# A change to a kernel

A Trainium2 kernel in raw Bass. Each change is traced through the code before it is run; then its result is given, and at the end why.

## The inputs

From the reference program:

~~~python
D_MODEL = 1024
BATCH = 1
SEQ = 1024
DEPTH = 1
GRID_W = 64
CTX_LEN = 256
N_MIXERS = 4
D_MIX = D_MODEL
D_GROUP = D_MIX // N_MIXERS
CHUNK = 64
SHORT_CONV = 3
N_DIR = 2
EPS = 1e-6
N_MOD = 6
GLA_HEADS = 4
GLA_DK = D_GROUP // (2 * GLA_HEADS)
GLA_DV = D_GROUP // GLA_HEADS
GLA_RANK = 16
GLA_TAU = 16.0
HY_ORDER = 2
HY_EMB = 33
HY_BANDS = (HY_EMB - 1) // 2
HY_FILTER_HIDDEN = 64
HY_DECAY_TARGET = 1e-2
HY_FAST_DECAY = 0.3
HY_SLOW_DECAY = 1.5
MB_HEADS = 4
MB_HEADDIM = D_GROUP // MB_HEADS
MB_STATE = 128
MB_GROUPS = 2
MB_CONV_CH = D_GROUP + 2 * MB_GROUPS * MB_STATE
DN_HEADS = 4
DN_DK = D_GROUP // DN_HEADS
DN_DV = D_GROUP // DN_HEADS
N_EXPERTS = 16
EC_CAPACITY = 2
D_EXPERT = 1024
GLA_COLS = 2 * GLA_HEADS * GLA_DK + 2 * D_GROUP + N_DIR * GLA_RANK
HY_COLS = (HY_ORDER + 1) * D_GROUP
MB_COLS = D_GROUP + MB_CONV_CH + N_DIR * MB_HEADS
DN_COLS = 4 * D_GROUP + 2 * N_DIR * DN_HEADS
D_IN_PROJ = GLA_COLS + HY_COLS + MB_COLS + DN_COLS
F32 = jnp.float32
~~~

The reference program's inputs, by name, type and shape:

~~~text
x: float32 [1, 1024, 1024]
c: float32 [1, 1024]
ctx: float32 [1, 256, 1024]
c_ctx: float32 [1024]
w_mod: float32 [1, 1024, 6144]
b_mod: float32 [1, 6144]
norm_g: float32 [1, 4, 1024]
w_in: float32 [1, 1024, 3640]
w_out: float32 [1, 1024, 1024]
gla_w2: float32 [1, 2, 16, 128]
gla_b: float32 [1, 2, 128]
gla_norm: float32 [1, 256]
hy_conv_w: float32 [1, 3, 768]
hy_conv_b: float32 [1, 768]
hy_w1: float32 [1, 33, 64]
hy_b1: float32 [1, 64]
hy_w2: float32 [1, 64, 64]
hy_b2: float32 [1, 64]
hy_w3: float32 [1, 64, 64]
hy_b3: float32 [1, 64]
hy_w4: float32 [1, 64, 1024]
hy_freq: float32 [1, 3, 64]
hy_d: float32 [1, 2, 256]
mb_conv_w: float32 [1, 3, 768]
mb_conv_b: float32 [1, 768]
mb_a_log: float32 [1, 2, 4]
mb_dt_bias: float32 [1, 2, 4]
mb_d: float32 [1, 4]
mb_norm: float32 [1, 256]
dn_conv_w: float32 [1, 3, 768]
dn_a_log: float32 [1, 2, 4]
dn_dt_bias: float32 [1, 2, 4]
dn_norm: float32 [1, 256]
moe_router: float32 [1, 1024, 16]
moe_w_gate: float32 [1, 16, 1024, 1024]
moe_w_up: float32 [1, 16, 1024, 1024]
moe_w_down: float32 [1, 16, 1024, 1024]
~~~

## The kernel

This version passes the check below. Parts that the changes do not touch are left out, as marked.

~~~python
import math
from collections import namedtuple
from contextlib import contextmanager
import numpy as np
import concourse.bass as bass
from concourse import mybir
F32 = mybir.dt.float32
F32R = mybir.dt.float32r
U32 = mybir.dt.uint32
ACT = mybir.ActivationFunctionType
ALU = mybir.AluOpType
AX = mybir.AxisListType
P = 128
D = 1024
# ... lines 15 to 32 left out
NE = 16
# ... lines 34 to 74 left out
        offs, at = {}, 0
# ... lines 76 to 81 left out
HT = HALF // P
# ... lines 83 to 108 left out
    def __init__(self, nc, at, end=SBUF_END):
        self.nc, self.at, self.end = nc, at, end
# ... lines 111 to 126 left out
def Stage(nc, name, sems):
    if len(SPENT) > SPENT_MAX:
        nc.clear_and_free_semaphores(list(SPENT))
        nc.all_engine_barrier()
        SPENT.clear()
    named = {}
    for n in sems.split():
        n, _, ring = n.partition("*")
        got = [nc.alloc_semaphore(f"{name}_{n}{i}") for i in range(int(ring or 1))]
        SPENT.extend(got)
        named[n] = got if ring else got[0]
    with nc.Block() as block:
        yield namedtuple("Signals", ["block", *named])(block, *named.values())
# ... lines 140 to 142 left out
def modulate(nc, S, A):
    with Stage(nc, "mod", f"cond silu_c tabs params rows_in padded x_in*{XB} w_in*8 ss rt xs_done tr evac_a evac_v prod "
                          "row_a row_v cols_done pcols_t m1 chain") as s:
# ... lines 146 to 243 left out
        def _(dve):
            ch = Chain(dve, s.chain)
# ... lines 246 to 292 left out
        def _(pe):
# ... lines 294 to 304 left out
            for i in range(8):
                pe.wait_ge(s.w_in[i], 16)
                j = i // 4
                for n in range(2):
                    for kk in range(PIECE_K):
                        k = PIECE_K * (i % 4) + kk
                        g = 32 * (k % 4)
                        last = nc.tensor.matmul(S.ps[g:g + 32, 2 + 2 * j + n, :], pad[:, k, :],
                                                wm[i][:, kk, n * 512:(n + 1) * 512], start=(k < 4), stop=(k >= 4),
# ... lines 314 to 332 left out
def project_conv(nc, S, A, name, blocks, plan, ctx=True, side=None):
# ... lines 334 to 336 left out
    lat = [not ctx or bool(b.get("latents")) for b in blocks]
    mine = [[c for c in range(NC) if not (lat[i] and chunks[c][0] < CTX)] for i in range(len(blocks))]
    base = [sum(len(m) for m in mine[:i]) for i in range(len(blocks) + 1)]
    lo = [LAT_AT if x else CTX_AT for x in lat]
    with Stage(nc, name, "zeroed prod evac centre conv_ch conv_done tok_t tok_e cm_done "
# ... lines 342 to 345 left out
        NB = len(blocks)
        toks = [i for i, b in enumerate(blocks) if b["tok"] is not None]
        groups = {i: ((2, 6), (6, 10)) if lat[i] else ((0, 2), (2, 6), (6, 10)) for i in toks}
        turned = {i: sum(len(groups[j]) for j in toks if j < i) for i in toks}
# ... lines 350 to 353 left out
        def dst(i):
            return blocks[i]["cm"] if blocks[i]["cm"] is not None else out[i % 2][:, :]
        @s.block.gpsimd
        def _(pool):
# ... lines 358 to 361 left out
            last.then_inc(s.zeroed, 1)
        def to_tokens(pe, i):
            b = blocks[i]
# ... lines 365 to 379 left out
        def _(pe):
            pe.wait_ge(S.w_ready, S.w_count)
            for i, b in enumerate(blocks):
                for c in mine[i]:
                    t0, n = chunks[c]
                    if i >= 2 and base[i - 2] + sum(x <= c for x in mine[i - 2]):
                        pe.wait_ge(s.evac, base[i - 2] + sum(x <= c for x in mine[i - 2]))
# ... lines 387 to 390 left out
                if i >= 1 and blocks[i - 1]["tok"] is not None:
# ... lines 392 to 394 left out
            if blocks[NB - 1]["tok"] is not None:
                to_tokens(pe, NB - 1)
        @s.block.scalar
        def _(act):
            act.wait_ge(s.zeroed, 1)
            def finish(i):
                b = blocks[i]
                act.wait_ge(s.conv_done, i + 1)
                if i >= 2 and blocks[i - 2]["tok"] is not None and blocks[i - 2]["cm"] is None:
# ... lines 404 to 410 left out
            for i, b in enumerate(blocks):
# ... lines 412 to 442 left out
        def _(dve):
            ch = Chain(dve, s.conv_ch)
            def copy_tokens(i):
                b = blocks[i]
                for g, (t0, t1) in enumerate(groups[i]):
# ... lines 448 to 451 left out
                    nc.vector.tensor_copy(b["tok"][:, t0 - a0:t1 - a0, :], src[:, :, b.get("sub", 0):P]
                                          ).then_inc(s.tok_e, 1)
            for i, b in enumerate(blocks):
                if i >= 1 and blocks[i - 1]["tok"] is not None:
# ... lines 456 to 466 left out
            if blocks[NB - 1]["tok"] is not None:
# ... lines 468 to 483 left out
def head_norm(nc, S, name, o, gate, norm_w, gate_first, block0, plan, colmajor, extra=None, loads=None):
    with Stage(nc, name, "sil weighed sq red rt chain tr cp") as s:
# ... lines 486 to 488 left out
        st = plan.take(name + "_stat", [P, 3, n])
# ... lines 490 to 495 left out
        def _(act):
# ... lines 497 to 500 left out
            for i in range(4):
                act.wait_ge(s.tr, i + 1)
                kb, half = i // 2, i % 2
                if colmajor:
                    d = S.yT[:, block0 + kb, :].rearrange("p (r w) -> p w r", w=GRID_W)
                    d = d[:, half * 32:half * 32 + 32, :]
                    src = S.ps[:, i % 2, :].rearrange("p (w r) -> p w r", r=GRID_H)
                else:
                    d = S.yT[:, block0 + kb, half * 512:half * 512 + 512]
# ... lines 510 to 512 left out
        def _(dve):
            ch = Chain(dve, s.chain)
# ... lines 515 to 536 left out
        def _(pe):
            pe.wait_ge(s.sq, 1)
            for i in range(4):
                kb, half = i // 2, i % 2
                if i >= 2:
                    pe.wait_ge(s.cp, i - 1)
                for t in range(4):
                    last = nc.tensor.transpose(S.ps[:, i % 2, t * P:(t + 1) * P],
                                               o[:, half * 4 + t, kb * P:(kb + 1) * P], S.t("ident"))
# ... lines 546 to 550 left out
def gla(nc, S, A):
    plan = Plan(nc, S.stage_at)
    v = plan.take("gla_v", [P, T, DG])
    og = plan.take("gla_og", [P, LT, DG])
# ... lines 555 to 564 left out
    with Stage(nc, "gla_p", "tabs ones w2 w2_in prod evac tp tp_out z e1 e2 abs_done chain wm_in*4 mod_in g_one added "
# ... lines 566 to 577 left out
        for t in range(T):
            jobs.append((t, 256, 512 if t >= CT else 256))
            dsts.append([(v[:, t, :], 0, DG)] + ([(og[:, t - CT, :], DG, DG)] if t >= CT else []))
        @s.block.sync
        def _(sp):
# ... lines 583 to 600 left out
            sp.dma_start(A["rows"], mrow[:, 0, :]).then_inc(s.rows_st, 16)
# ... lines 602 to 652 left out
        def _(act):
# ... lines 654 to 676 left out
            rows = S.ps[:, 6:8, 0:320].rearrange("p b (t c) -> p b t c", c=64)
            nc.scalar.activation(S.dn_raw[:, :, :].rearrange("p (b t) c -> p b t c", b=2), rows[:, :, :, 32:48], ACT.Copy)
            dtf = S.dt[:, :, :, :].rearrange("p (b t) d h -> p b t (d h)", b=2)
            nc.scalar.activation(dtf, rows[:, :, :, 0:8], ACT.Copy).then_inc(s.g_out, 1)
# ... lines 681 to 689 left out
        def _(dve):
            ch = Chain(dve, s.chain)
# ... lines 692 to 715 left out
    plan.at = mark
    with Stage(nc, "gla_s", "cum exps prep_v prep_p attn masked o kv s_use s_ch o_out chain") as s:
# ... lines 718 to 727 left out
        U = units()
        N = len(U)
# ... lines 730 to 733 left out
        def _(pe):
            for n in range(N + 2):
                if n < N:
# ... lines 737 to 743 left out
                if 1 <= n <= N:
# ... lines 745 to 773 left out
        def _(act):
            for n in range(N):
# ... lines 776 to 787 left out
        def _(pool):
            for n in range(N):
# ... lines 790 to 800 left out
        def _(dve):
            ch = Chain(dve, s.chain)
# ... lines 803 to 838 left out
            for n in range(N + 3):
                if NX <= n - 3:
                    take(n - 3)
                if NX <= n < N:
                    prep(n)
                if 1 <= n <= N:
# ... lines 845 to 847 left out
    plan.at = mark
    head_norm(nc, S, "gla_n", o, og, S.gla_norm, False, 0, plan, False)
# ... lines 850 to 907 left out
def mamba(nc, S, A):
# ... lines 909 to 922 left out
    blocks = []
    for b in range(6):
        cm = None if b < 2 else (bT if b < 4 else cT)[:, b % 2, :]
        tok = (xt if b < 2 else bt)[:, :, (b % 2) * P:(b % 2 + 1) * P] if b < 4 else None
        blocks.append(dict(col=256 + b * P, tap=24 + b, step=6, bias=42 + b, silu=True, colmajor=True, cm=cm, tok=tok,
                           latents=b >= 4))
    for b in range(2):
        blocks.append(dict(col=b * P, tap=66, step=1, bias=None, silu=False, colmajor=True, cm=None,
                           tok=z[:, :, b * P:(b + 1) * P], latents=True))
    project_conv(nc, S, A, "mb_c", blocks, Plan(nc, small), side=gates)
    plan.at = mark
    with Stage(nc, "mb_s", "rows rel seg cb at xdt xde y y_out st s_new chain") as s:
# ... lines 935 to 940 left out
        U = units()
        N = len(U)
# ... lines 943 to 946 left out
        def _(pe):
            for n in range(N + 2):
                if NX <= n < N:
# ... lines 950 to 957 left out
                    last.then_inc(s.rows, 1)
# ... lines 959 to 962 left out
                if 1 <= n <= N:
# ... lines 964 to 988 left out
        def _(act):
            for n in range(NX, N):
                act.wait_ge(s.rel, n + 1 - NX)
                nc.scalar.activation(sg[n % 2][:, :, :], sg[n % 2][:, :, :], ACT.Exp).then_inc(s.seg, 1)
        @s.block.gpsimd
        def _(pool):
            for n in range(N):
                _, st, d, t = U[n]
                if n >= NX + 3:
                    pool.wait_ge(s.y, n - 2 - NX)
                if n >= 3:
                    pool.wait_ge(s.st, n - 2)
                nc.gpsimd.tensor_tensor(xd[n % 3][:, :].rearrange("p (h v) -> p h v", v=HV),
                                        xt[:, t, :].rearrange("p (h v) -> p h v", v=HV),
                                        dt[:, t, d, :].unsqueeze(2).to_broadcast([P, HEADS, HV]), ALU.mult
                                        ).then_inc(s.xdt, 1)
                pool.wait_ge(s.xdt, n + 1)
                nc.gpsimd.tensor_tensor(xe[n % 3][:, :].rearrange("p (h v) -> p h v", v=HV),
                                        xd[n % 3][:, :].rearrange("p (h v) -> p h v", v=HV),
                                        eu[:, 1, d, t * HEADS:(t + 1) * HEADS].unsqueeze(2).to_broadcast([P, HEADS, HV]),
                                        ALU.mult).then_inc(s.xde, 1)
        @s.block.vector
        def _(dve):
            ch = Chain(dve, s.chain)
            for d in range(2):
                ch(nc.vector.memset(St[d][:, :], 0.0))
            def front(n):
                _, st, d, t = U[n]
                dve.wait_ge(s.rows, n + 1 - NX)
                if n >= NX + 2:
                    dve.wait_ge(s.at, n - 1 - NX)
                for h in range(HEADS):
                    c = t * HEADS + h
                    last = nc.vector.scalar_tensor_tensor(sg[n % 2][:, h, :], S.ps[:, n % 2, h * P:(h + 1) * P],
                                                          cu[:, 0, d, c:c + 1], S.t("neg_" + "fb"[d]),
                                                          ALU.subtract, ALU.add)
                last.then_inc(s.rel, 1)
            def scores(n):
                dve.wait_ge(s.seg, n + 1 - NX)
                dve.wait_ge(s.cb, n + 1 - NX)
                if n >= NX + 2:
                    dve.wait_ge(s.y, n - 1 - NX)
                nc.vector.tensor_tensor(am[n % 2][:, :, :].rearrange("p (g r) c -> p g r c", g=2),
                                        sg[n % 2][:, :, :].rearrange("p (g r) c -> p g r c", g=2),
                                        S.ps[:, 2 + n % 2, 0:DG].rearrange("p (g c) -> p g c", g=2).unsqueeze(2)
                                        .to_broadcast([P, 2, 2, P]), ALU.mult).then_inc(s.at, 1)
            def tail(m):
                _, st, d, t = U[m]
                cols = slice(t * HEADS, (t + 1) * HEADS)
                if m >= NX:
                    dve.wait_ge(s.y, m + 1 - NX)
                    ch(nc.vector.tensor_tensor(yo[m % 2][:, :].rearrange("p (h v) -> p h v", v=HV),
                                               S.ps[:, 4 + m % 2, DG:2 * DG].rearrange("p (h v) -> p h v", v=HV),
                                               eu[:, 0, d, cols].unsqueeze(2).to_broadcast([P, HEADS, HV]), ALU.mult))
                    if not st < T - st + 1:
                        dve.wait_ge(s.y_out, 2 * (T + 1 - st) + (1 - d) + 1 - NX)
                        ch(nc.vector.tensor_tensor(yo[m % 2][:, :], yo[m % 2][:, :], o[:, t - CT, :], ALU.add))
                    nc.vector.tensor_tensor(o[:, t - CT, :], yo[m % 2][:, :], S.ps[:, 4 + m % 2, 0:DG], ALU.add
                                            ).then_inc(s.y_out, 1)
                sd = St[d][:, :].rearrange("p (h v) -> p h v", v=HV)
                ch(nc.vector.tensor_tensor(sd, sd, eu[:, 2, d, cols].unsqueeze(2).to_broadcast([P, HEADS, HV]), ALU.mult))
                dve.wait_ge(s.st, m + 1)
                nc.vector.tensor_tensor(St[d][:, :], St[d][:, :], S.ps[:, 6 + m % 2, 0:DG], ALU.add
                                        ).then_inc(s.s_new, 1)
            for n in range(N + 3):
                if n >= 3:
                    tail(n - 3)
                if NX <= n - 1 < N:
                    scores(n - 1)
                if NX <= n < N:
                    front(n)
    plan.at = mark
    def skip(dve, ch):
        xl = xt[:, CT:T, :]
        for h in range(HEADS):
            hs = slice(h * HV, (h + 1) * HV)
            ch(nc.vector.scalar_tensor_tensor(o[:, :, hs], xl[:, :, hs], S.mb_d[:, h:h + 1], o[:, :, hs],
# ... lines 1066 to 1072 stand in the diff
    return x[:, t, d, :].unsqueeze(2).to_broadcast([P, HEADS, HV])
def deltanet(nc, S, A):
    plan = Plan(nc, S.stage_at)
    vt = plan.take("dn_v", [P, T, DG])
    kt = plan.take("dn_k", [P, T, DG])
    o = plan.take("dn_o", [P, LT, DG])
    work_at = plan.at
    kT = plan.take("dn_kT", [P, 2, TOK])
    qT = plan.take("dn_qT", [P, 2, SEQ])
    og = plan.take("dn_og", [P, LT, DG])
    ga = plan.take("dn_g", [P, T, 2, HEADS])
    be = plan.take("dn_beta", [P, T, 2, HEADS])
    bec = plan.take("dn_beta_cum", [P, T, 2, HEADS])
    cu = plan.take("dn_cum", [P, 3, 2, T * HEADS])
    eu = plan.take("dn_cum_exp", [P, 3, 2, T * HEADS])
    dec = plan.take("dn_state_decay", [P, 2, T, 2])
    mark = plan.at
    qt = nc.alloc_sbuf_tensor_at("dn_q", [P, LT, DG], F32, offset=work_at - LT * DG * 4)
    blocks = []
    for b in range(6):
        tok = (qt, kt, vt)[b // 2][:, :, (b % 2) * P:(b % 2 + 1) * P]
        blocks.append(dict(col=b * P, tap=48 + b, step=6, bias=None, silu=True, colmajor=False, cm=None, tok=tok,
                           latents=b < 2))
    project_conv(nc, S, A, "dn_c", blocks, Plan(nc, work_at))
    gates_and_norms(nc, S, A, qt, kt, qT, kT, S.dn_raw, ga, be, bec, cu, eu, dec, og, Plan(nc, mark))
    low = Plan(nc, S.yT_at + 2 * SEQ * 4)
    bl = low.take("dn_block_l", [P, DB, DB])
    bd = low.take("dn_block_inv", [P, DB, DB])
    low = Plan(nc, S.yT_at + 6 * SEQ * 4, S.hT_at)
    bu = low.take("dn_block_u", [P, DB, DB])
    btmp = low.take("dn_block_tmp", [P, DB * DB])
    ring = Plan(nc, S.stage_at - KD * WCOLS * 4, S.stage_at)
    MT, AT, B1, B2 = [[ring.take(f"dn_{n}{i}", [P, HEADS, P]) for i in range(4)] for n in ("mT", "attnT", "diag", "diagT")]
    mt_in = [nc.alloc_semaphore(f"dn_mt_in{i}") for i in range(4)]
    bd_in = [nc.alloc_semaphore(f"dn_bd_in{i}") for i in range(4)]
    at_in = [nc.alloc_semaphore(f"dn_at_in{i}") for i in range(4)]
    ma_st = [nc.alloc_semaphore(f"dn_ma_st{i}") for i in range(DN_RING)]
    g_in = nc.alloc_semaphore("dn_gather")
# ... lines 1111 to 1121 stand in the diff
            q = blocks_at(st, d) + 4 * h
            ap = bass.AP(tensor=A["dn_ma"].tensor, offset=n * P * 1024 + h * P,
# ... lines 1124 to 1148 stand in the diff
            sp.dma_start(B1[i][c, :, c], ap).then_inc(bd_in[i], 16)
    def load_mt(sp, st):
        for d in range(2):
            i = 2 * d + st % 2
            sp.dma_start(flat(MT[i]), A["dn_ma"][2 * st + d, :, 0:512]).then_inc(mt_in[i], 16)
    def load_attn(sp, st):
        for d in range(2):
            i = 2 * d + st % 2
            sp.dma_start(flat(AT[i]), A["dn_ma"][2 * st + d, :, 512:1024]).then_inc(at_in[i], 16)
    def clear(ops, ch):
        ch(ops.memset(bd[:, :, :], 0.0))
        return ops.memset(bd[:, :, :].rearrange("q r c -> q (r c)")[:, 0:DB * DB:DB + 1], 1.0)
    def take_blocks(ops):
        ops.tensor_copy(bl[64:P, :, :], bu[64:P, :, :])
        return ops.tensor_copy(bl[0:64, :, :], bu[0:64, :, :].rearrange("q r c -> q c r"))
    def substitute(ops, ch):
        for j in range(DB - 1):
            i, c = DB - 1 - j, j + 1
            t = btmp[:, 0:i * c].rearrange("q (i c) -> q i c", c=c)
            ch(ops.tensor_tensor(t, bl[:, j + 1:DB, j:j + 1].to_broadcast([P, i, c]),
                                 bd[:, j:j + 1, 0:c].to_broadcast([P, i, c]), ALU.mult))
            last = ops.tensor_tensor(bd[:, j + 1:DB, 0:c], bd[:, j + 1:DB, 0:c], t, ALU.subtract)
            if j < DB - 2:
# ... lines 1172 to 1178 stand in the diff
        MA = [plan.take(f"dn_ma{i}", [P, 2, HEADS, P]) for i in range(DN_RING)]
        def load(eng, n):
            _, st, d, t = U[n]
            rows = A["dn_cum"][(d * T + t) * HEADS:(d * T + t + 1) * HEADS, :].rearrange("h c -> (h c)")
            eng.dma_start(flat(R[n % 5]), rows.partition_broadcast(P)).then_inc(s.r_in[n % 5], 16)
        @s.block.sync
        def _(sp):
            def store(n):
                b = n % DN_RING
                sp.wait_ge(s.mt, n + 1)
                if n < NX:
                    sp.dma_start(A["dn_ma"][n, :, 0:512], MA[b][:, 0, :, :].rearrange("p h c -> p (h c)")
                                 ).then_inc(ma_st[b], 16)
                    return
                sp.wait_ge(s.at, lat(n))
                sp.dma_start(A["dn_ma"][n], MA[b][:, :, :, :].rearrange("p a h c -> p (a h c)")).then_inc(ma_st[b], 16)
            def blocks(n):
                sp.wait_ge(s.mt, n + 1)
# ... lines 1197 to 1213 stand in the diff
            for st in range(2):
                load_mt(sp, st)
            sp.wait_ge(s.taken, 1)
            collect(sp, 1)
# ... lines 1218 to 1226 stand in the diff
                if n < HEAD + 2:
                    pe.wait_ge(s.kb, n + 1)
                else:
                    pe.wait_ge(s.kb_v, n - HEAD - 1)
                if n >= 1:
                    if n - 1 < HEAD:
                        pe.wait_ge(s.kbc, n)
                    else:
                        pe.wait_ge(s.kbc_a, n - HEAD)
                for p in range(2):
                    last = nc.tensor.transpose(S.ps[:, 6, p * P:(p + 1) * P], Kb[n % 2][:, p * P:(p + 1) * P], S.t("ident"))
                last.then_inc(s.kbt, 1)
            def gate(t):
                if t > OG_AHEAD:
                    pe.wait_ge(s.og_out, t - OG_AHEAD)
                for k in range(KD):
                    last = nc.tensor.matmul(S.ps[:, 7, 0:DG], S.hT[:, k, (CT + t) * P:(CT + t + 1) * P],
                                            S.w[:, k, 768:768 + DG], start=(k == 0), stop=(k == KD - 1))
                last.then_inc(s.og, 1)
            gate(OG_AHEAD)
            turn(0)
            for n in range(N):
                _, st, d, t = U[n]
                ts_ = slice(t * P, (t + 1) * P)
                if n < HEAD:
                    pe.wait_ge(s.kbc, n + 1)
                else:
                    pe.wait_ge(s.kbc_a, n + 1 - HEAD)
                if n >= 2:
                    pe.wait_ge(s.mt, n - 1)
                for h in range(HEADS):
                    r = slice((h % 2) * HV, (h % 2 + 1) * HV)
                    last = nc.tensor.matmul(S.ps[:, 2 * (n % 2) + h % 2, h // 2 * P:(h // 2 + 1) * P], kT[r, h // 2, ts_],
                                            KbT[n % 2][r, h // 2, :], start=True, stop=True)
                last.then_inc(s.kk, 1)
                if n + 1 < N:
                    turn(n + 1)
                if HEAD <= n < HEAD + LT - OG_AHEAD - 1:
                    gate(n - HEAD + OG_AHEAD + 1)
                if n >= NX:
                    m = n - NX
                    if m >= 1:
                        pe.wait_ge(s.at, m)
                    tl = slice((t - CT) * P, (t - CT + 1) * P)
                    for h in range(HEADS):
                        r = slice((h % 2) * HV, (h % 2 + 1) * HV)
                        last = nc.tensor.matmul(S.ps[:, 4 + h % 2, h // 2 * P:(h // 2 + 1) * P], kT[r, h // 2, ts_],
                                                qT[r, h // 2, tl], start=True, stop=True)
                    last.then_inc(s.qk, 1)
        @s.block.scalar
        def _(act):
            for n in range(N):
                _, st, d, t = U[n]
                act.wait_ge(s.r_in[n % 5], 16 * (n // 5 + 1))
                for h in range(HEADS):
                    c = t * HEADS + h
                    last = nc.scalar.activation(R[n % 5][:, h, :], R[n % 5][:, h, :], ACT.Relu,
                                                bias=cu[:, 0, d, c:c + 1], scale=-1.0)
                last.then_inc(s.e0, 1)
                act.wait_ge(s.e0, n + 1)
                nc.scalar.activation(flat(R[n % 5]), flat(R[n % 5]), ACT.Exp, scale=-1.0).then_inc(s.e, 1)
                if n >= HEAD:
                    act.wait_ge(s.kbt, n + 1)
                    nc.scalar.activation(KbT[n % 2][:, :, :].rearrange("p a c -> p (a c)"), S.ps[:, 6, 0:DG], ACT.Copy
                                         ).then_inc(s.kbc_a, 1)
                for g in range(OG_AHEAD, LT):
                    if n == (0 if g == OG_AHEAD else HEAD + g - OG_AHEAD):
                        act.wait_ge(s.og, g - OG_AHEAD + 1)
                        nc.scalar.activation(og[:, g, :], S.ps[:, 7, 0:DG], ACT.Copy).then_inc(s.og_out, 1)
                if 2 <= n < N - 3:
                    act.wait_ge(s.mt, n - 1)
                    if n - 2 >= HEAD:
                        act.wait_ge(s.em_v, n - 2 - HEAD + 1)
                    elif n - 2 >= NX:
                        act.wait_ge(s.em, lat(n - 2))
                    load(nc.scalar, n + 3)
        @s.block.gpsimd
        def _(pool):
            pc = Chain(pool, s.pchain)
            def scaled(n):
                _, st, d, t = U[n]
                if n >= 2:
                    pool.wait_ge(s.kbt, n - 1)
                heads = lambda x: x.rearrange("p (h v) -> p h v", v=HV)
                nc.gpsimd.tensor_tensor(heads(Kb[n % 2][:, :]), heads(kt[:, t, :]), row_cols(be, t, d), ALU.mult
# ... lines 1312 to 1317 stand in the diff
                scaled(n + 2)
                if n >= NX:
                    pool.wait_ge(s.e, n + 1)
                    if n >= DN_RING:
                        pool.wait_ge(ma_st[n % DN_RING], stored(n % DN_RING, n))
                    tri = S.t("tri_" + "fb"[d]).unsqueeze(1).to_broadcast([P, HEADS, P])
                    nc.gpsimd.tensor_tensor(MA[n % DN_RING][:, 1, :, :], R[n % 5][:, :, :], tri, ALU.mult).then_inc(s.em, 1)
            pool.wait_ge(s.em, HEAD - NX)
            pool.wait_ge(g_in, gathered(0))
            take_blocks(nc.gpsimd).then_inc(s.taken, 1)
            pool.wait_ge(s.taken, 1)
            pool.wait_ge(s.cleared, 1)
            substitute(nc.gpsimd, pc).then_inc(s.sub, 1)
        @s.block.vector
        def _(dve):
            by_row = lambda x: x.rearrange("p (a r) c -> p r a c", r=2)
            pairs = lambda b: S.ps[:, b:b + 2, 0:2 * P].rearrange("p r (a c) -> p r a c", c=P)
            def turned(n):
                dve.wait_ge(s.kbt, n + 1)
                nc.vector.tensor_copy(KbT[n % 2][:, :, :].rearrange("p a c -> p (a c)"), S.ps[:, 6, 0:DG]).then_inc(s.kbc, 1)
            def scaled(n):
                _, st, d, t = U[n]
                dve.wait_ge(s.kbt, n - 1)
                heads = lambda x: x.rearrange("p (h v) -> p h v", v=HV)
                nc.vector.tensor_tensor(heads(Kb[n % 2][:, :]), heads(kt[:, t, :]), row_cols(be, t, d), ALU.mult
                                        ).then_inc(s.kb_v, 1)
            def products(n):
                dve.wait_ge(s.e, n + 1)
                dve.wait_ge(s.kk, n + 1)
                if n >= DN_RING:
                    dve.wait_ge(ma_st[n % DN_RING], stored(n % DN_RING, n))
                nc.vector.tensor_tensor(by_row(MA[n % DN_RING][:, 0, :, :]), by_row(R[n % 5][:, :, :]), pairs(2 * (n % 2)), ALU.mult
                                        ).then_inc(s.mt, 1)
                if n >= NX:
                    m = n - NX
                    if n < HEAD:
                        dve.wait_ge(s.em, m + 1)
                    else:
                        tri = S.t("tri_" + "fb"[U[n][2]]).unsqueeze(1).to_broadcast([P, HEADS, P])
                        nc.vector.tensor_tensor(MA[n % DN_RING][:, 1, :, :], R[n % 5][:, :, :], tri, ALU.mult
                                                ).then_inc(s.em_v, 1)
                        dve.wait_ge(s.em_v, n - HEAD + 1)
                    dve.wait_ge(s.qk, m + 1)
                    nc.vector.tensor_tensor(by_row(MA[n % DN_RING][:, 1, :, :]), by_row(MA[n % DN_RING][:, 1, :, :]), pairs(4), ALU.mult
                                            ).then_inc(s.at, 1)
            turned(0)
            for n in range(HEAD):
                if n + 1 < HEAD:
                    turned(n + 1)
                products(n)
            for n in range(HEAD, N):
                if n + 2 < N:
                    scaled(n + 2)
                products(n)
                if n == HEAD + LT - OG_AHEAD:
                    dve.wait_ge(s.og_out, LT - OG_AHEAD)
                    for x in B1:
                        last = nc.vector.memset(x[:, :, :], 0.0)
                    last.then_inc(s.zeroed, 1)
    plan = Plan(nc, mark)
    with Stage(nc, "dn_s", "p5 p_sb pd tb dt rhs y yc z zc dz x tr wt ws vn qo ke kv s_new av o_out zero taken sub d_st chain "
                           "pchain") as s:
        Pm = [plan.take(f"dn_p{d}", [P, HEADS, P]) for d in range(2)]
        DT = [plan.take(f"dn_invT{d}", [P, HEADS, P]) for d in range(2)]
        rhs = [plan.take(f"dn_rhs{d}", [P, HEADS, 2, HV]) for d in range(2)]
        St = [plan.take(f"dn_state{d}", [P, DG]) for d in range(2)]
        Y = [plan.take(f"dn_uw{d}", [P, 2, HEADS, HV]) for d in range(2)]
        Z = plan.take("dn_z", [P, HEADS, P])
        wT = [plan.take(f"dn_wT{d}", [P, 2, P]) for d in range(2)]
        vn = [plan.take(f"dn_vnew{d}", [P, DG]) for d in range(2)]
        ke = [plan.take(f"dn_kend{d}", [P, DG]) for d in range(2)]
        oq = [plan.take(f"dn_oq{d}", [P, DG]) for d in range(2)]
        top, bot = slice(0, HV), slice(HV, P)
        early, late = (top, bot), (bot, top)
        def unit(st, d):
            return 2 * st + d, ORDER["fb"[d]][st], 4 * d, 2 * d + st % 2
        @s.block.sync
# ... lines 1395 to 1407 stand in the diff
                sp.wait_ge(s.z, 2 * st - 2)
                for d in range(2):
                    load_blocks(sp, st, d)
                load_mt(sp, st)
                if st >= 4:
                    sp.wait_ge(s.av, 2 * st - 2 - NX)
                load_attn(sp, st)
        @s.block.gpsimd
        def _(pool):
            pc = Chain(pool, s.pchain)
            for g in (1, 2):
                if g > 1:
                    pool.wait_ge(s.d_st, 16 * (g - 1))
                pc(clear(nc.gpsimd, pc))
                pool.wait_ge(g_in, gathered(g))
                take_blocks(nc.gpsimd).then_inc(s.taken, 1)
                pool.wait_ge(s.taken, g)
                substitute(nc.gpsimd, pc).then_inc(s.sub, 1)
        @s.block.tensor
        def _(pe):
            def p5(st, d):
                n, t, b, i = unit(st, d)
                pe.wait_ge(mt_in[i], 16 * (st // 2 + 1))
                if d == 0:
                    pe.wait_ge(bd_in[i], 64 * (st // 2 + 1))
                else:
                    pe.wait_ge(s.tb, n + 1)
                if st:
                    pe.wait_ge(s.zc, n - 1)
                D = (B1, B2)[d][i]
                for h in range(HEADS):
                    last = nc.tensor.matmul(S.ps[:, b, h * P:(h + 1) * P], MT[i][:, h, :], D[:, h, :],
                                            start=True, stop=True)
                last.then_inc(s.p5, 1)
            def pd(st, d):
                n, t, b, i = unit(st, d)
                pe.wait_ge(s.p_sb, n + 1)
                pe.wait_ge(s.tb, n + 1)
                if st:
                    pe.wait_ge(s.wt, n - 1)
                D = (B2, B1)[d][i]
                for h in range(HEADS):
                    last = nc.tensor.matmul(S.ps[:, b + 1, h * P:(h + 1) * P], Pm[d][:, h, :], D[:, h, :],
                                            start=True, stop=True)
                last.then_inc(s.pd, 1)
            def y(st, d):
                n, t, b, i = unit(st, d)
                pe.wait_ge(s.dt, n + 1)
                pe.wait_ge(s.rhs, n + 1)
                for h in range(HEADS):
                    last = nc.tensor.matmul(S.ps[:, b + 1, h * P:(h + 1) * P], DT[d][:, h, :],
                                            rhs[d][:, h, :, :].rearrange("p a c -> p (a c)"), start=True, stop=True)
                last.then_inc(s.y, 1)
            def z(st):
                for h in range(HEADS):
                    for d in range(2):
                        n, t, b, i = unit(st, d)
                        e, l = early[d], late[d]
                        if h == 0:
                            pe.wait_ge(s.yc, n + 1)
                        ins = nc.tensor.matmul(S.ps[l, b, h * P:(h + 1) * P].rearrange("p (a c) -> p a c", a=2),
                                               MT[i][e, h, l], Y[d][e, :, h, :], start=True, stop=True)
                        if h == HEADS - 1:
                            ins.then_inc(s.z, 1)
            def dz(st):
                for h in range(HEADS):
                    for d in range(2):
                        n, t, b, i = unit(st, d)
                        l = late[d]
                        if h == 0:
                            pe.wait_ge(s.zc, n + 1)
                        ins = nc.tensor.matmul(S.ps[l, b + 1, h * P:(h + 1) * P], DT[d][l, h, l], Z[l, h, :],
                                               start=True, stop=True)
                        if h == HEADS - 1:
                            ins.then_inc(s.dz, 1)
            def tr(st, d):
                n, t, b, i = unit(st, d)
# ... lines 1485 to 1507 left out
            def kv(st, d):
# ... lines 1509 to 1513 left out
                for h in range(HEADS):
                    r, c = slice((h % 2) * HV, (h % 2 + 1) * HV), slice(h * HV, (h + 1) * HV)
# ... lines 1516 to 1518 left out
            def av(st, d):
# ... lines 1520 to 1524 left out
                for h in range(HEADS):
                    c = slice(h * HV, (h + 1) * HV)
# ... lines 1527 to 1559 left out
        def _(act):
            def k_end(st, d):
# ... lines 1562 to 1564 left out
                for h in range(HEADS):
                    c, q = slice(h * HV, (h + 1) * HV), t * HEADS + h
                    last = nc.scalar.activation(ke[d][:, c], kt[:, t, c], ACT.Copy, scale=eu[:, 1, d, q:q + 1])
                last.then_inc(s.ke, 1)
            def right(st, d):
# ... lines 1570 to 1572 left out
                for h in range(HEADS):
                    c = slice(h * HV, (h + 1) * HV)
# ... lines 1575 to 1579 left out
            for b in range(DN_RING):
                act.wait_ge(ma_st[b], stored(b, N))
# ... lines 1582 to 1607 left out
        def _(dve):
            ch = Chain(dve, s.chain)
# ... lines 1610 to 1623 left out
            def state(st, d):
                n, t, b, i = unit(st, d)
                dve.wait_ge(s.kv, n + 1)
                for p in range(2):
                    c = slice(p * P, (p + 1) * P)
# ... lines 1629 to 1631 left out
            def queries(st, d):
# ... lines 1633 to 1635 left out
                cols = slice(t * HEADS, (t + 1) * HEADS)
# ... lines 1637 to 1693 left out
    SPENT.extend(mt_in + bd_in + at_in + ma_st + [g_in])
    head_norm(nc, S, "dn_n", o, og, S.dn_norm, False, 6, Plan(nc, work_at), False,
              loads=lambda sp: load_weights(sp, S, A, HY0, HY_COLS))
def gates_and_norms(nc, S, A, qt, kt, qT, kT, raw, ga, be, bec, cu, eu, dec, og, plan):
    with Stage(nc, "dn_l", "sqq sqk redq redk rt qn kn tr tr_a tr_v biased sg ab e1 e2 ea sp sums cums exps rows_t rows_o "
                           "rows_st og og_out chain") as s:
# ... lines 1700 to 1704 left out
        rows = plan.take("dn_rows", [T * 8, P])
# ... lines 1706 to 1712 left out
        def _(sp):
            sp.wait_ge(s.rows_o, 1)
            sp.dma_start(A["dn_cum"], rows[:, :]).then_inc(s.rows_st, 16)
            sp.wait_ge(s.rows_st, 16)
        @s.block.tensor
        def _(pe):
            pe.wait_ge(S.w_ready, S.w_count)
            for t in range(OG_AHEAD):
# ... lines 1721 to 1723 left out
                last.then_inc(s.og, 1)
# ... lines 1725 to 1746 left out
        def _(act):
# ... lines 1748 to 1764 left out
            for t in range(OG_AHEAD):
                act.wait_ge(s.og, t + 1)
                nc.scalar.activation(og[:, t, :], S.ps[:, 5 + 2 * t, 0:DG], ACT.Copy).then_inc(s.og_out, 1)
# ... lines 1768 to 1775 left out
            nc.scalar.activation(rows[:, :], S.ps[0:T * 8, 4, 0:P], ACT.Copy).then_inc(s.rows_o, 1)
        @s.block.vector
        def _(dve):
            ch = Chain(dve, s.chain)
# ... lines 1780 to 1822 left out
        self.nc, self.A, self.at = nc, A, plan.at
# ... lines 1824 to 1832 left out
        A, bs, fr, ws = self.A, self.bs, self.fr, self.ws
# ... lines 1834 to 1875 left out
def hyena(nc, S, A):
# ... lines 1877 to 1880 left out
    blocks = []
    for b in range(6):
        cm = S.yT[:, 2 + b % 2, :] if b >= 4 else None
        tok = (v if b < 2 else x1)[:, :, (b % 2) * P:(b % 2 + 1) * P] if b < 4 else None
        blocks.append(dict(col=b * P, tap=b, step=6, bias=18 + b, silu=False, colmajor=False, cm=cm, tok=tok,
# ... lines 1886 to 1888 left out
    project_conv(nc, S, A, "hy_c", blocks, plan, ctx=False, side=side)
# ... lines 1890 to 1896 left out
    with Stage(nc, "hy_f", "win_in tables taps tapped zeroed sd") as s:
# ... lines 1898 to 1922 left out
        def _(dve):
            dve.wait_ge(s.win_in, 16)
            for i in range(2 * LT):
# ... lines 1926 to 1932 left out
                if lt == 0:
                    dve.wait_ge(s.tapped, i + 1)
                    nc.vector.memset(tap[i % 2][0:1, 1, :], 0.0).then_inc(s.zeroed, 1)
        @s.block.gpsimd
        def _(pool):
            for i in range(2 * LT):
                lt, q = i // 2, i % 2
                pool.wait_ge(s.tapped, i + 1)
                if lt == 0:
                    pool.wait_ge(s.zeroed, i + 1)
# ... lines 1943 to 1947 left out
    kb = plan.take("hy_k_b", [P, 2, HT, 2, DG])
    with Stage(nc, "hy_k", "tab*2 sums even prod d_in chain") as s:
# ... lines 1950 to 1982 left out
        def _(dve):
            ch = Chain(dve, s.chain)
            dve.wait_ge(s.d_in, 16)
            for b in range(HT):
# ... lines 1987 to 1994 left out
                nc.vector.tensor_tensor(flat(kb, 0), S.ps[:, bank + 3, :], ev[b % 2][:, 1, :], ALU.add)
                nc.vector.tensor_tensor(flat(kb, 1), S.ps[:, bank + 3, :], ev[b % 2][:, 1, :], ALU.subtract
# ... lines 1997 to 2001 left out
    with Stage(nc, "hy_d", "tab w_out fwd even x pq uw y inv z fin") as s:
# ... lines 2003 to 2066 left out
        def _(dve):
            for o in range(2):
                for b in range(HT):
# ... lines 2070 to 2078 left out
                    for p, k in ((p1, kr), (p2, kb)):
# ... lines 2080 to 2111 left out
def project_out(nc, S, A):
    wo = S.w_out
    low = Plan(nc, S.hT_at, S.hT_at + KD * D * 4)
    rows = low.take("row_broadcasts", [P, 3, D])
# ... lines 2116 to 2122 left out
    st = low.take("out_stats", [P, LT, 8])
    x1, affT = S.x1, S.affT
    with Stage(nc, "out", "rows_in r_in x_in*2 y ss rt y_sc x1d ss2 rt2 h2m h2d h2s*2 tr ht_a ht_v lg mx ex af at at_o "
                          "chain zero zst") as s:
        @s.block.sync
        def _(sp):
            sp.dma_start(rt[:, :, :], A["moe_router"][0].rearrange("(k p) n -> p k n", p=P)).then_inc(s.r_in, 16)
            for j in range(3):
                sp.dma_start(rows[:, j, :], A["rows"][j, :].partition_broadcast(P)).then_inc(s.rows_in, 16)
# ... lines 2132 to 2149 left out
        def _(pool):
            for t in range(LT):
# ... lines 2152 to 2156 left out
                nc.gpsimd.tensor_tensor(h2[t % 2][:, :], h2[t % 2][:, :], rows[:, 2, :], ALU.add).then_inc(s.h2d, 1)
# ... lines 2158 to 2181 left out
        def _(pe):
            pe.wait_ge(s.r_in, 16)
# ... lines 2184 to 2226 left out
        def _(dve):
            ch = Chain(dve, s.chain)
# ... lines 2229 to 2232 left out
            for t in range(LT + 3):
# ... lines 2234 to 2245 left out
                if t < LT:
# ... lines 2247 to 2251 left out
                    nc.vector.scalar_tensor_tensor(tm[t % 2][:, :], y, st[:, t, 2:3], rows[:, 0, :], ALU.mult, ALU.mult
# ... lines 2253 to 2258 left out
                    nc.vector.scalar_tensor_tensor(h2[t % 2][:, :], x1[:, t, :], st[:, t, 2:3], rows[:, 1, :],
# ... lines 2260 to 2265 left out
PIECES, RAW, RING, EARLY = 12, 6, 4, 4
# ... lines 2267 to 2278 left out
def experts(nc, S, A):
    N = NE * PIECES
# ... lines 2281 to 2294 left out
    lists, second = 2 * HALF_AT, slice(HALF_AT, HALF_AT + NE)
# ... lines 2296 to 2304 left out
    with Stage(nc, "moe", "chain picked turned cols hi lo used xtr xh_done xl_done sg hid atr ah al y") as s:
        @s.block.sync
        def _(sp):
            for q in range(EARLY, N):
# ... lines 2309 to 2341 left out
        def product(pe, q, h, l, bank):
            k0, w = 2 * piece_at(q)[2], q % RING
            pe.wait_ge(s.lo, q + 1)
            for k in range(2):
                for j in range(2):
                    out, c, kk = S.ps[:, bank + j, :], k * D + j * 512, k0 + k
                    nc.tensor.matmul(out, h[:, kk, :], wh[w][:, c:c + 512], start=kk == 0, stop=False)
                    nc.tensor.matmul(out, h[:, kk, :], wl[w][:, c:c + 512], start=False, stop=False)
                    last = nc.tensor.matmul(out, l[:, kk, :], wh[w][:, c:c + 512], start=False, stop=kk == KD - 1)
            last.then_inc(s.used, 1)
        @s.block.tensor
        def _(pe):
            pe.wait_ge(s.picked, 1)
            first = slice(0, NE)
# ... lines 2356 to 2409 left out
        def _(act):
# ... lines 2411 to 2436 left out
            weigh(act, NE - 1, N)
# ... lines 2438 to 2455 left out
        def _(dve):
            ch = Chain(dve, s.chain)
            R = CAP // 8
            for r in range(R):
                src = S.affT if r == 0 else work
                c = slice(8 * r, 8 * r + 8)
# ... lines 2462 to 2496 left out
def finish(nc, S, A):
# ... lines 2498 to 2501 left out
    st = plan.take("moe_stats", [P, LT, 3])
    with Stage(nc, "fin", f"g_in m_in*{LT} ss rt chain sc out st") as s:
        @s.block.sync
        def _(sp):
            sp.dma_start(g[:, :], A["rows"][3, :].partition_broadcast(P)).then_inc(s.g_in, 16)
# ... lines 2507 to 2523 left out
        def _(dve):
            ch = Chain(dve, s.chain)
            dve.wait_ge(s.g_in, 16)
# ... lines 2527 to 2534 left out
def program(nc, A, stages=STAGES):
# ... lines 2536 to 2579 left out
    with nc.psum_tensor("ps", [P, 8, BANK], F32) as ps, nc.semaphore("w_ready") as w_ready, \
# ... lines 2581 to 2586 left out
        with Stage(nc, "init", "done") as s:
# ... lines 2588 to 2596 left out
        with Stage(nc, "end", "") as s:
# ... lines 2598 to 2607 left out
def declare(nc, arrays):
    A = {n: nc.dram_tensor("in_" + n, a.shape, F32, kind="ExternalInput").ap() for n, a in arrays.items()}
    A["rows"] = nc.dram_tensor("rows", (4, D), F32, kind="Internal").ap()
    for n, shape in (("dn_cum", (T * 8, P)), ("dn_ma", (2 * T, P, 1024)), ("dn_d", (3, P, 1024)), ("dn_u", (2, P, 1024))):
        A[n] = nc.dram_tensor(n, shape, F32, kind="Internal").ap()
# ... lines 2613 to 2626 left out
~~~

## The check

Each version is built for the chip and then run in the instruction-level simulator with its race detector on. The run must end, and the outputs must be finite and agree with the reference within bounds. A version can fail by a data race, a semaphore race, a deadlock, NaN or inf, wrong values, a read of memory that it has not written, or a refusal by the build. The simulator fills memory that was never written with NaN and refuses most reads of bytes that still belong to an earlier tile. The race detector takes semaphore waits and drains, with what follows from them, as order. Queue order serves between TensorE's matmuls and transposes, except in the row-tile case below; on another engine it does not order a compute instruction's write after an earlier compute instruction's read, whatever the distance. It also counts as data races, when nothing orders them, two engines on one PSUM bank and 32-partition quadrant, reads included; two matmuls from different row tiles of one tiling mode into one bank and quadrant; and two Pool instructions in which different Q7 cores both read or both write the same 16 partitions, the cores being counted from each operand's start partition. A wait on an engine's compute instruction covers its earlier compute instructions. Most reads of SBUF or PSUM bytes last written under another tensor's name are refused, padding included.

## Change 1, to the kernel above

~~~diff
--- before.py
+++ after.py
@@ -1066,7 +1066,7 @@
                                               ALU.mult, ALU.add))
     head_norm(nc, S, "mb_n", o, z, S.mb_norm, True, 4, plan, True, skip)
 DB = 32
-DN_GROUP = 8
+DN_STEPS = (0, 3, 7, 10)
 DN_RING = 4
 OG_AHEAD = 2
 def row_cols(x, t, d):
@@ -1111,11 +1111,14 @@
     flat = lambda x: x[:, :, :].rearrange("p h c -> p (h c)")
     U = units()
     N = len(U)
-    HEAD = DN_GROUP + 3
+    FIRST, SECOND = 2 * DN_STEPS[1], 2 * DN_STEPS[2]
+    HEAD = FIRST + 3
     def lat(n):
         return n + 1 - NX
+    def group(st):
+        return sum(st >= x for x in DN_STEPS[1:])
     def blocks_at(st, d):
-        return d * 64 + st % 4 * 16
+        return d * 64 + (st - DN_STEPS[group(st)]) * 16
     def gather(sp, n):
         _, st, d, _ = U[n]
         for h in range(HEADS):
@@ -1124,25 +1127,28 @@
                          ap=[[DB * 1024 + DB, 4], [1024, DB], [1, DB]])
             sp.dma_start(bu[q:q + 4, :, :], ap).then_inc(g_in, 16)
     def gathered(g):
-        return 16 * (g + 1) if g < 2 else 32 + 64 * (N - 2 * DN_GROUP)
+        return 32 * (g + 1) if g < 2 else 64 + 64 * (N - SECOND)
     def stored(b, n):
-        return sum(80 if m < 2 * DN_GROUP else 16 for m in range(b, n, DN_RING))
+        return sum(80 if m < SECOND else 16 for m in range(b, n, DN_RING))
     def store_blocks(sp, n, tile, sem):
         _, st, d, _ = U[n]
-        at = st // 4 * P * 1024 + blocks_at(st, d) * 1024
+        at = group(st) * P * 1024 + blocks_at(st, d) * 1024
         for b in range(4):
             c = slice(DB * b, DB * b + DB)
             ap = bass.AP(tensor=A["dn_u"].tensor, offset=at + b * 1024, ap=[[DB, DB], [4096, HEADS], [1, DB]])
             sp.dma_start(ap, tile[c, 0, :, c]).then_inc(sem, 16)
     def collect(sp, g):
         for b in range(DN_RING):
-            sp.wait_ge(ma_st[b], stored(b, (g + 1) * DN_GROUP))
-        sp.dma_start(bu[:, :, :].rearrange("q r c -> q (r c)"), A["dn_u"][g]).then_inc(g_in, 16)
+            sp.wait_ge(ma_st[b], stored(b, 2 * DN_STEPS[g + 1]))
+        rows = 16 * (DN_STEPS[g + 1] - DN_STEPS[g])
+        for d in range(2):
+            q = slice(64 * d, 64 * d + rows)
+            sp.dma_start(bu[q, :, :].rearrange("q r c -> q (r c)"), A["dn_u"][g, q, :]).then_inc(g_in, 16)
     def put_blocks(sp, g, sem):
         sp.dma_start(A["dn_d"][g], bd[:, :, :].rearrange("q r c -> q (r c)")).then_inc(sem, 16)
     def load_blocks(sp, st, d):
         i = 2 * d + st % 2
-        at = st // 4 * P * 1024 + blocks_at(st, d) * 1024
+        at = group(st) * P * 1024 + blocks_at(st, d) * 1024
         for b in range(4):
             c = slice(DB * b, DB * b + DB)
             ap = bass.AP(tensor=A["dn_d"].tensor, offset=at + b * 1024, ap=[[DB, DB], [4096, HEADS], [1, DB]])
@@ -1172,7 +1178,7 @@
                 ch(last)
         return last
     plan = Plan(nc, mark)
-    with Stage(nc, "dn_a", "r_in*5 e0 e kb kb_v kbt kbc kbc_a em em_v kk qk mt at og og_out zeroed cleared taken sub d_st chain pchain") as s:
+    with Stage(nc, "dn_a", "r_in*5 e0 e kb kb_v kbt kbc kbc_a em em_v kk qk mt at og og_out zeroed emptied cleared taken sub d_st chain pchain") as s:
         R = [plan.take(f"dn_rel{i}", [P, HEADS, P]) for i in range(5)]
         Kb = [plan.take(f"dn_k_beta{i}", [P, DG]) for i in range(2)]
         KbT = [plan.take(f"dn_k_betaT{i}", [P, 2, P]) for i in range(2)]
@@ -1197,17 +1203,16 @@
                 store_blocks(sp, n, MA[n % DN_RING], ma_st[n % DN_RING])
             for n in range(5):
                 load(sp, n)
-            for n in range(DN_GROUP):
+            for n in range(FIRST):
                 blocks(n)
                 store(n)
-            store(DN_GROUP)
+            sp.wait_ge(s.emptied, 1)
             collect(sp, 0)
-            blocks(DN_GROUP)
-            for n in range(DN_GROUP + 1, HEAD):
+            for n in range(FIRST, HEAD):
                 blocks(n)
                 store(n)
             for n in range(HEAD, N):
-                if n < 2 * DN_GROUP:
+                if n < SECOND:
                     blocks(n)
                 store(n)
             sp.wait_ge(s.zeroed, 1)
@@ -1218,9 +1223,8 @@
             sp.wait_ge(s.sub, 1)
             put_blocks(sp, 0, s.d_st)
             sp.wait_ge(s.d_st, 16)
-            for st in range(2):
-                for d in range(2):
-                    load_blocks(sp, st, d)
+            for d in range(2):
+                load_blocks(sp, 0, d)
         @s.block.tensor
         def _(pe):
             def turn(n):
@@ -1312,6 +1316,7 @@
                                         ).then_inc(s.kb, 1)
             scaled(0)
             scaled(1)
+            nc.gpsimd.memset(bu[:, :, :], 0.0).then_inc(s.emptied, 1)
             clear(nc.gpsimd, pc).then_inc(s.cleared, 1)
             for n in range(HEAD):
                 _, st, d, t = U[n]
@@ -1395,13 +1400,15 @@
         def _(sp):
             for b in range(DN_RING):
                 sp.wait_ge(ma_st[b], stored(b, N))
+            for d in range(2):
+                load_blocks(sp, 1, d)
             for st in range(2, T):
                 if st == 3:
                     sp.wait_ge(s.taken, 1)
-                    for n in range(2 * DN_GROUP, N):
+                    for n in range(SECOND, N):
                         gather(sp, n)
-                if st in (4, 8):
-                    g = st // 4
+                if st in DN_STEPS:
+                    g = group(st)
                     sp.wait_ge(s.sub, g)
                     put_blocks(sp, g, s.d_st)
                     sp.wait_ge(s.d_st, 16 * g)
~~~

### Trace

1. Hunks in order.
   - `DN_GROUP = 8` becomes `DN_STEPS = (0, 3, 7, 10)`.
   - `FIRST`, `SECOND`, `HEAD`, `group`, `blocks_at` are redefined (rows of bu, bl, bd, dn_u, dn_d).
   - `gathered`, `stored` change the counts on g_in and ma_st.
   - `store_blocks`, `load_blocks` change DRAM offsets.
   - `collect` becomes two partial DMAs into bu.
   - Stage dn_a gains the semaphore emptied.
   - The SP loop of dn_a is reordered and waits on emptied.
   - The tail of dn_a loads blocks of step 0 only.
   - Pool gains a memset of bu.
   - SP of dn_s loads step 1, gathers from SECOND, and puts blocks at steps 3 and 7.

2. Constants. T is 10 chunks (1280 tokens), CT is 2, LT is 8. N is 20, and NX is 4, since context units carry no attention. FIRST = 6, SECOND = 14, HEAD = 9 (was 11). `group` gives 0 for steps 0..2, 1 for 3..6, 2 for 7..9, so `DN_STEPS[group(st)]` never indexes past 7. `blocks_at` gives d*64 + 0, 16, 32 and, in group 1, 48. Sixteen rows each stay inside a direction's 64. dn_u has 2 planes and dn_d has 3; store_blocks runs only for n < 14, so planes 0 and 1 suffice.

3. Do the counts on ma_st match? In the SP loop, n = 0..5 give blocks plus store, 6..8 the same, 9..13 pass `if n < SECOND`, and 14..19 store only. So m < 14 adds 64 + 16 = 80, later ones 16, as `stored` says. collect(0) waits stored(b, 6): 160, 160, 80, 80. Everything issued then is n = 0..5, slots 0 and 1 twice, 2 and 3 once, so the counts are exact.

4. collect(1) waits stored(b, 14) = 320, 320, 240, 240 after all stores are issued. Could n = 16's +16 help slot 0 reach 320? products(16) first runs `dve.wait_ge(ma_st[n % DN_RING], stored(n % DN_RING, n))`, that is 320, and the store waits on mt from products(16). Likewise n = 14 in slot 2 is preceded by a wait at 240. No foreign increment can meet these waits.

5. Partial rows of bu. collect(0) moves rows = 48 into partitions 0..47 and 64..111; rows 48..63 and 112..127 of dn_u's plane 0 are never written, and they are not read either. take_blocks reads all 128 partitions of bu, so partitions 48..63 and 112..127 need a writer under bu's name. That is `nc.gpsimd.memset(bu[:, :, :], 0.0).then_inc(s.emptied, 1)`. SP runs `sp.wait_ge(s.emptied, 1)` before collect(0), and Pool then waits g_in at gathered(0). Memset to SP, to DMA, to Pool is a chain of semaphores, which also covers the different Q7 cores that the Trainium skill's GPSIMD page warns about (take_blocks starts its first copy at partition 64). Zero bl leaves those rows of bd the identity, so they stay finite.

6. Pool neighbours of the memset: scaled(1) writes Kb before it, and clear writes bd after it. The operands are disjoint and memset of SBUF is legal on Pool. bu and btmp take 4 KiB each within yT's blocks 6 and 7; no new space is asked. Does the wait on emptied block SP? Pool reaches it after scaled(0) and scaled(1), whose kbt wait starts only at n >= 2. SP therefore advances.

7. g_in. Group 0: two DMAs, 32. collect(1): 64 rows per direction, two DMAs, total 64, issued after `sp.wait_ge(s.taken, 1)`, so after the wait at 32. Group 2: gather issues 4 DMAs per unit for n = 14..19, adding 64 * 6 = 384, total 448 = gathered(2). They begin after dn_s's taken reaches 1, which follows the wait at 64. Each wait needs all increments issued up to it. Gather fills rows 0..47 per direction; the rest keep group 1's written data.

8. HEAD = 9. Pool scales up to unit HEAD + 1 = 10, and DVE begins with scaled(11). turn(n) for n < 11 waits kb, and turn(11) waits kb_v at 1: agreed. turned covers 0..8, act covers 9 on with kbc_a 1; turn(10) waits kbc_a 1. kk(9) waits kbc_a 1 as well. em has HEAD - NX = 5 increments, n = 4..8. At n = 16 act waits em_v at 6, which is unit 14, the one whose R slot it refills.

9. Gates. PE issues gate(3..7) at n = 9..13; act copies g = 3..7 at n = 10..14. gate(4) at n = 10 waits og_out 2, done by act at n = 10 after kbc_a, with kbt 11 from turn(11 - 1) already issued. DVE at n = 15 waits og_out 6, reached at act n = 14. No cycle, and B1's zeroing still follows the last read of the weights it overlies.

10. Could Pool and SP of dn_a deadlock over the moved collect? For n = 8 Pool waits stored(0, 8) = 160, from units 0 and 4, issued before collect(0). n = 6 needs 80 on slot 2, also earlier. collect(0) itself waits for transfers of issued DMAs. Products of units 4 and 5 need em from Pool, which does not wait on g_in until its loop ends. The order holds.

11. Step 1's blocks. SP waited d_st 16 in dn_a after put_blocks(0), and waited zeroed, so in dn_s load_blocks(1, d) reads landed dn_d[0] into zeroed B1[1] and B1[3]. bd_in of those slots reaches 64, which p5(1, 0) awaits as 64 * (1 // 2 + 1). Each later trip adds another 64 per slot: st = 3 gives 128, as before.

12. dn_s, SP at st = 3: wait taken 1, gather, then group(3) = 1, sub 1, put, d_st 16, then load. The clear of bd for g = 1 follows dn_a's finished put. Pool's g = 2 waits d_st 16 before clearing. At st = 7: group 2, sub 2, put, d_st 32; 10 is outside range(2, T). Pool waits only for g_in and d_st from SP, so once SP has reached its waits on taken, sub and d_st, these resolve without PE; its waits on z and av are PE's. Gather reads dn_ma[14..19], covered by the opening waits at stored(b, N). Load of step 7 reads plane 2, step 6 plane 1, rows 48..63.

13. Left unseen: parts of the PE, act and DVE bodies of dn_s in lines 1485 to 1693, which may name bd_in; their printed contract, 64 per load and slot, is unchanged. One more semaphore is allocated; SPENT_MAX is not printed.

14. Weighing: no count, row range or order disagrees. The riskiest new access is take_blocks reading bu rows that no DMA filled; the memset with `sp.wait_ge(s.emptied, 1)` closes it. The forecast is that this version passes, with the remaining doubt in the unseen lines.

Verdict before the run: it passes the check (chance of passing: 90 in 100).

### Result

The version passed the check. It also gave the right result on a Trainium2 chip.

## Why change 1 passed

A near version produced NaN or inf:

~~~text
NonfiniteError: dn_u has 32768 nan elements, 25%
~~~

From that version to this one:

~~~diff
--- before.py
+++ after.py
@@ -1128,5 +1128,5 @@
             sp.dma_start(bu[q:q + 4, :, :], ap).then_inc(g_in, 16)
     def gathered(g):
-        return 16 * (g + 1) if g < 2 else 32 + 64 * (N - SECOND)
+        return 32 * (g + 1) if g < 2 else 64 + 64 * (N - SECOND)
     def stored(b, n):
         return sum(80 if m < SECOND else 16 for m in range(b, n, DN_RING))
@@ -1141,5 +1141,8 @@
         for b in range(DN_RING):
             sp.wait_ge(ma_st[b], stored(b, 2 * DN_STEPS[g + 1]))
-        sp.dma_start(bu[:, :, :].rearrange("q r c -> q (r c)"), A["dn_u"][g]).then_inc(g_in, 16)
+        rows = 16 * (DN_STEPS[g + 1] - DN_STEPS[g])
+        for d in range(2):
+            q = slice(64 * d, 64 * d + rows)
+            sp.dma_start(bu[q, :, :].rearrange("q r c -> q (r c)"), A["dn_u"][g, q, :]).then_inc(g_in, 16)
     def put_blocks(sp, g, sem):
         sp.dma_start(A["dn_d"][g], bd[:, :, :].rearrange("q r c -> q (r c)")).then_inc(sem, 16)
@@ -1176,5 +1179,5 @@
         return last
     plan = Plan(nc, mark)
-    with Stage(nc, "dn_a", "r_in*5 e0 e kb kb_v kbt kbc kbc_a em em_v kk qk mt at og og_out zeroed cleared taken sub d_st chain pchain") as s:
+    with Stage(nc, "dn_a", "r_in*5 e0 e kb kb_v kbt kbc kbc_a em em_v kk qk mt at og og_out zeroed emptied cleared taken sub d_st chain pchain") as s:
         R = [plan.take(f"dn_rel{i}", [P, HEADS, P]) for i in range(5)]
         Kb = [plan.take(f"dn_k_beta{i}", [P, DG]) for i in range(2)]
@@ -1204,4 +1207,5 @@
                 blocks(n)
                 store(n)
+            sp.wait_ge(s.emptied, 1)
             collect(sp, 0)
             for n in range(FIRST, HEAD):
@@ -1313,4 +1317,5 @@
             scaled(0)
             scaled(1)
+            nc.gpsimd.memset(bu[:, :, :], 0.0).then_inc(s.emptied, 1)
             clear(nc.gpsimd, pc).then_inc(s.cleared, 1)
             for n in range(HEAD):
~~~

The easiest place to break is group 0 of the block inversion. It now holds three steps, so each direction fills 3 * 16 = 48 of its 64 rows, while `take_blocks` and `substitute` still work on all 128 partitions.

The near version kept `sp.dma_start(bu[:, :, :]..., A["dn_u"][g])`, which copies the whole plane. In plane 0, rows 48..63 and 112..127 are never stored: 32 rows of 1024 elements are 32768, and 32768 of the 131072 in the plane is 25%. Both numbers in the message fit that read exactly. The deciding rule comes from the message and the stated check: unwritten memory holds NaN, and a copy that reads it is refused.

This version cuts each copy to `rows = 16 * (DN_STEPS[g + 1] - DN_STEPS[g])`, so only stored rows are read. `nc.gpsimd.memset(bu[:, :, :], 0.0)` writes the partitions the copies skip, and `sp.wait_ge(s.emptied, 1)` orders it before them. Two copies per group need `gathered` to count 32 each.

In the old kernel, four steps in each of groups 0 and 1, the two that `collect` copies, filled all 64 rows of each direction, which protected the full-plane copy.

The trace in hindsight. The forecast was right. Step 5 decided it: partial copies read 48 stored rows per direction, and the memset supplies the rest of `bu`. Step 7's counts, 32, 64 and 64 + 384 = 448, match `gathered`; steps 3 and 4's 160, 80, 320 and 240 match `stored`. Step 13 left the unseen lines of dn_s and `SPENT_MAX` open; the pass settles both for this version in the simulator, and the chip run gave the right result.

To carry over. When fixed groups become uneven, recount the rows each group really stores, check every full-size copy or compute over them, and see that skipped rows have an ordered writer and that semaphore totals match the new number of copies.
